# Attention phase: Q/K projections reworked chunk by chunk, with norm sums, score stages and transposes interleaved at a finer grain

A Trainium2 kernel in Tile, reviewed for correctness before it was run.

## The reference

~~~python
import math
import jax, jax.numpy as jnp
from jax import lax
import numpy as np
D_MODEL = 1024
BATCH = 1
SEQ = 1024
DEPTH = 2
DEC_BATCH = 8
DEC_SEQ = 1
PAST_LEN = 1024
PAGE_SIZE = 128
N_MIXERS = 2
N_A = (DEPTH + 1) // 2
N_B = DEPTH // 2
D_RNN = D_MODEL
LRU_BLOCKS = 4
LRU_BW = D_RNN // LRU_BLOCKS
LRU_C = 8.0
CONV_W = 4
N_HEADS = 16
N_KV = 4
GROUP = N_HEADS // N_KV
HEAD_DIM = 64
Q_DIM = N_HEADS * HEAD_DIM
KV_DIM = N_KV * HEAD_DIM
QKV_DIM = Q_DIM + 2 * KV_DIM
WINDOW = 128
BLOCK = WINDOW
D_FF = 4 * D_MODEL
RMS_EPS = 1e-6
NEG_INF = -1e30
kernel_name = "hybrid_rglru_swa_sink_decoder_step"
def rms_norm(x, g):
    xf = x.astype(jnp.float32)
    y = xf * lax.rsqrt(jnp.mean(xf * xf, axis=-1, keepdims=True) + RMS_EPS)
    return (y * g.astype(jnp.float32)).astype(x.dtype)
def causal_conv(x, prev, w, b):
    t = x.shape[1]
    xp = jnp.concatenate([prev.astype(x.dtype), x], axis=1)
    y = xp[:, 0:t] * w[0]
    for k in range(1, CONV_W):
        y = y + xp[:, k:k + t] * w[k]
    return y + b, xp[:, t:]
def rg_lru(x, h0, w_a, b_a, w_x, b_x, lam):
    n, t, _ = x.shape
    f32 = jnp.float32
    xf = x.astype(f32)
    xb = xf.reshape(n, t, LRU_BLOCKS, LRU_BW)
    r = jax.nn.sigmoid(jnp.einsum('ntkb,kbc->ntkc', xb, w_a.astype(f32)).reshape(n, t, D_RNN) + b_a.astype(f32))
    i = jax.nn.sigmoid(jnp.einsum('ntkb,kbc->ntkc', xb, w_x.astype(f32)).reshape(n, t, D_RNN) + b_x.astype(f32))
    log_a = -LRU_C * r * jax.nn.softplus(-lam.astype(f32))
    a = jnp.exp(log_a)
    u = jnp.sqrt(-jnp.expm1(2.0 * log_a)) * (i * xf)
    def step(h, au):
        a_t, u_t = au
        h = a_t * h + u_t
        return h, h
    h_last, hs = lax.scan(step, h0.astype(f32), (a.swapaxes(0, 1), u.swapaxes(0, 1)))
    return hs.swapaxes(0, 1).astype(x.dtype), h_last.astype(h0.dtype)
def recurrent_block(x, h0, conv_prev, w_in, conv_w, conv_b, w_a, b_a, w_x, b_x, lam, w_out):
    u = x @ w_in
    gate, xr = jnp.split(u, 2, axis=-1)
    xc, conv_new = causal_conv(xr, conv_prev, conv_w, conv_b)
    y, h_new = rg_lru(xc, h0, w_a, b_a, w_x, b_x, lam)
    return (y * jax.nn.gelu(gate)) @ w_out, h_new, conv_new
def qkv_heads(x, w_qkv, q_g, k_g):
    n, t, _ = x.shape
    q, k, v = jnp.split(x @ w_qkv, [Q_DIM, Q_DIM + KV_DIM], axis=-1)
    q = rms_norm(q.reshape(n, t, N_KV, GROUP, HEAD_DIM), q_g)
    k = rms_norm(k.reshape(n, t, N_KV, HEAD_DIM), k_g)
    v = v.reshape(n, t, N_KV, HEAD_DIM)
    return q, k, v
def alibi_slopes():
    h = jnp.arange(1, N_HEADS + 1, dtype=jnp.float32)
    return jnp.exp2(-8.0 * h / N_HEADS).reshape(N_KV, GROUP)
def sink_attention(q, k, v, dist, mask, sinks):
    s = jnp.einsum('...qkgd,...skd->...kgqs', q, k).astype(jnp.float32) * (HEAD_DIM ** -0.5)
    s = s - alibi_slopes()[:, :, None, None] * dist.astype(jnp.float32)
    s = jnp.where(mask, s, NEG_INF)
    sink = sinks.astype(jnp.float32).reshape(N_KV, GROUP)[:, :, None, None]
    m = jnp.maximum(jnp.max(s, axis=-1, keepdims=True), sink)
    e = jnp.exp(s - m)
    p = e / (jnp.sum(e, axis=-1, keepdims=True) + jnp.exp(sink - m))
    return jnp.einsum('...kgqs,...skd->...qkgd', p.astype(v.dtype), v)
def swa_prompt(x, w_qkv, q_g, k_g, sinks, w_out, w_buf):
    n, t, _ = x.shape
    nb = t // BLOCK
    q, k, v = qkv_heads(x, w_qkv, q_g, k_g)
    qb = q.reshape(n, nb, BLOCK, N_KV, GROUP, HEAD_DIM)
    def with_prev(z):
        zb = z.reshape(n, nb, BLOCK, N_KV, HEAD_DIM)
        prev = jnp.pad(zb, ((0, 0), (1, 0), (0, 0), (0, 0), (0, 0)))[:, :-1]
        return jnp.concatenate([prev, zb], axis=2)
    qi = jnp.arange(BLOCK)[:, None]
    si = jnp.arange(2 * BLOCK)[None, :]
    dist = qi + BLOCK - si
    key_pos = jnp.arange(nb)[:, None, None] * BLOCK + si[None] - BLOCK
    mask = (dist >= 0) & (dist < WINDOW) & (key_pos >= 0)
    o = sink_attention(qb, with_prev(k), with_prev(v), dist, mask[:, None, None], sinks)
    y = o.reshape(n, t, Q_DIM) @ w_out
    return y, k[:, t - w_buf:], v[:, t - w_buf:]
def swa_sample(x, k_cache, v_cache, w_qkv, q_g, k_g, sinks, w_out):
    n, s, _ = x.shape
    w_buf = k_cache.shape[1]
    q, k, v = qkv_heads(x, w_qkv, q_g, k_g)
    k_all = jnp.concatenate([k_cache.astype(k.dtype), k], axis=1)
    v_all = jnp.concatenate([v_cache.astype(v.dtype), v], axis=1)
    q_pos = PAST_LEN + jnp.arange(s)
    k_pos = jnp.concatenate([PAST_LEN - w_buf + jnp.arange(w_buf), q_pos])
    dist = q_pos[:, None] - k_pos[None, :]
    mask = (dist >= 0) & (dist < WINDOW)
    o = sink_attention(q, k_all, v_all, dist, mask, sinks)
    y = o.reshape(n, s, Q_DIM) @ w_out
    return y, k_all[:, s:], v_all[:, s:]
def sq_relu_mlp(x, w_up, w_down):
    return jnp.square(jax.nn.relu(x @ w_up)) @ w_down
def setup_inputs(seed: int = 0) -> dict:
    key = jax.random.key(seed)
    ks = jax.random.split(key, 24)
    f32 = jnp.float32
    w_buf = min(WINDOW, PAST_LEN)
    def nrm(k, shape, scale):
        return jax.random.normal(k, shape, f32) * scale
    u = jax.random.uniform(ks[15], (N_A, D_RNN), f32, minval=0.9, maxval=0.999)
    a_base = u ** (1.0 / LRU_C)
    lam = jnp.log(a_base) - jnp.log1p(-a_base)
    return {
        "x_prompt": nrm(ks[0], (BATCH, SEQ, D_MODEL), 1.0),
        "x_sample": nrm(ks[1], (DEC_BATCH, DEC_SEQ, D_MODEL), 1.0),
        "state_rglru_h": nrm(ks[2], (N_A, DEC_BATCH, D_RNN), 0.5),
        "state_rglru_conv": nrm(ks[3], (N_A, DEC_BATCH, CONV_W - 1, D_RNN), 1.0),
        "cache_swa_k": nrm(ks[4], (N_B, DEC_BATCH, w_buf, N_KV, HEAD_DIM), 1.0),
        "cache_swa_v": nrm(ks[5], (N_B, DEC_BATCH, w_buf, N_KV, HEAD_DIM), 1.0),
        "norm_mix_g": 1.0 + nrm(ks[6], (DEPTH, D_MODEL), 0.02),
        "norm_mlp_g": 1.0 + nrm(ks[7], (DEPTH, D_MODEL), 0.02),
        "lru_w_in": nrm(ks[8], (N_A, D_MODEL, 2 * D_RNN), D_MODEL ** -0.5),
        "lru_conv_w": nrm(ks[9], (N_A, CONV_W, D_RNN), CONV_W ** -0.5),
        "lru_conv_b": nrm(ks[10], (N_A, D_RNN), 0.01),
        "lru_w_a": nrm(ks[11], (N_A, LRU_BLOCKS, LRU_BW, LRU_BW), LRU_BW ** -0.5),
        "lru_b_a": nrm(ks[12], (N_A, D_RNN), 0.01),
        "lru_w_x": nrm(ks[13], (N_A, LRU_BLOCKS, LRU_BW, LRU_BW), LRU_BW ** -0.5),
        "lru_b_x": nrm(ks[14], (N_A, D_RNN), 0.01),
        "lru_lambda": lam,
        "lru_w_out": nrm(ks[16], (N_A, D_RNN, D_MODEL), D_RNN ** -0.5),
        "attn_w_qkv": nrm(ks[17], (N_B, D_MODEL, QKV_DIM), D_MODEL ** -0.5),
        "attn_q_norm": 1.0 + nrm(ks[18], (N_B, HEAD_DIM), 0.02),
        "attn_k_norm": 1.0 + nrm(ks[19], (N_B, HEAD_DIM), 0.02),
        "attn_sinks": nrm(ks[20], (N_B, N_HEADS), 0.5),
        "attn_w_out": nrm(ks[21], (N_B, Q_DIM, D_MODEL), Q_DIM ** -0.5),
        "mlp_w_up": nrm(ks[22], (DEPTH, D_MODEL, D_FF), D_MODEL ** -0.5),
        "mlp_w_down": nrm(ks[23], (DEPTH, D_FF, D_MODEL), 0.7 * D_FF ** -0.5),
    }
def reference(x_prompt, x_sample, state_rglru_h, state_rglru_conv, cache_swa_k, cache_swa_v,
              norm_mix_g, norm_mlp_g,
              lru_w_in, lru_conv_w, lru_conv_b, lru_w_a, lru_b_a, lru_w_x, lru_b_x, lru_lambda, lru_w_out,
              attn_w_qkv, attn_q_norm, attn_k_norm, attn_sinks, attn_w_out,
              mlp_w_up, mlp_w_down):
    n_p = x_prompt.shape[0]
    w_buf = cache_swa_k.shape[2]
    yp, ys = x_prompt, x_sample
    h_p_list, c_p_list, k_p_list, v_p_list = [], [], [], []
    h_s_list, c_s_list, k_s_list, v_s_list = [], [], [], []
    for layer in range(DEPTH):
        j = layer // N_MIXERS
        hp = rms_norm(yp, norm_mix_g[layer])
        hs = rms_norm(ys, norm_mix_g[layer])
        if layer % N_MIXERS == 0:
            params = (lru_w_in[j], lru_conv_w[j], lru_conv_b[j], lru_w_a[j], lru_b_a[j],
                      lru_w_x[j], lru_b_x[j], lru_lambda[j], lru_w_out[j])
            h0 = jnp.zeros((n_p, D_RNN), state_rglru_h.dtype)
            c0 = jnp.zeros((n_p, CONV_W - 1, D_RNN), hp.dtype)
            mp, h_p, c_p = recurrent_block(hp, h0, c0, *params)
            ms, h_s, c_s = recurrent_block(hs, state_rglru_h[j], state_rglru_conv[j], *params)
            h_p_list.append(h_p); c_p_list.append(c_p)
            h_s_list.append(h_s); c_s_list.append(c_s)
        else:
            mp, k_p, v_p = swa_prompt(hp, attn_w_qkv[j], attn_q_norm[j], attn_k_norm[j],
                                      attn_sinks[j], attn_w_out[j], w_buf)
            ms, k_s, v_s = swa_sample(hs, cache_swa_k[j], cache_swa_v[j], attn_w_qkv[j], attn_q_norm[j],
                                      attn_k_norm[j], attn_sinks[j], attn_w_out[j])
            k_p_list.append(k_p); v_p_list.append(v_p)
            k_s_list.append(k_s); v_s_list.append(v_s)
        yp = yp + mp
        ys = ys + ms
        yp = yp + sq_relu_mlp(rms_norm(yp, norm_mlp_g[layer]), mlp_w_up[layer], mlp_w_down[layer])
        ys = ys + sq_relu_mlp(rms_norm(ys, norm_mlp_g[layer]), mlp_w_up[layer], mlp_w_down[layer])
    return (yp, ys,
            jnp.stack(h_p_list), jnp.stack(c_p_list), jnp.stack(k_p_list), jnp.stack(v_p_list),
            jnp.stack(h_s_list), jnp.stack(c_s_list), jnp.stack(k_s_list), jnp.stack(v_s_list))
_drawn_inputs = setup_inputs
def setup_inputs(seed=0):
    import zlib
    import numpy as np
    out = dict(_drawn_inputs(seed))
    spreads = {}
    factors = {'norm_mlp_g': 2.911,
     'lru_b_a': 25.613,
     'lru_b_x': 8.0,
     'attn_q_norm': 45.392,
     'attn_k_norm': 7.856,
     'attn_sinks': 200.0}
    for name, (base, spread) in spreads.items():
        noise = np.random.default_rng([zlib.crc32(name.encode()), seed]).standard_normal(out[name].shape)
        drawn = base * np.exp(spread * noise) if base else spread * noise
        out[name] = __import__('jax').numpy.asarray(drawn.astype(out[name].dtype))
    for name, factor in factors.items():
        out[name] = (out[name] * factor).astype(out[name].dtype)
    return out
~~~

## The kernel before

This version passed the check below.

Parts that the change does not touch are left out, as marked.

~~~python
import math
from contextlib import ExitStack
import numpy as np
import concourse.bass as bass
import concourse.tile as tile
from concourse import mybir
from concourse._compat import with_exitstack
F32 = mybir.dt.float32
F32R = mybir.dt.float32r
AF = mybir.ActivationFunctionType
ALU = mybir.AluOpType
PSUM = bass.MemoryType.PSUM
P = 128
D = 1024
M8 = D // P
SEQ = 1024
NS = 8
NST = 52
T = SEQ + NS
CH = T // 3
NCH = 3
DFF = 4096
NB = SEQ // P
HALF = T // 2
CHUNKS = [range(0, 3), range(3, 6), range(6, 9), range(9, 12), range(12, 14)]
NSP = CHUNKS[-1][-1] + 1
RQ = 2 * P * max(len(c) for c in CHUNKS)
QT = T // 4
NPAIR = DFF // (2 * P)
EPS = 1e-6
MASKED = 256.0 * 1e30
SLOPES = [2.0 ** (-8.0 * (h + 1) / 16.0) for h in range(16)]
HEAD_PERM = [((2 * (t // 4) + u) * 4 + t % 4) for t in range(8) for u in range(2)]
VEC = {}
# ... lines 35 to 43 left out
NVEC = _off
C_DIST, C_ID, C_BLK = 0, 256, 384
NCONST = 512
LRU = [(s[0], int(s[1])) for s in (
    "c1 c0 x4 g0 c2 c3 r0 c4 x5 g1 c5 r1 x7 x6 g2 r2 c7 o5 c6 o0 o1 o3 g3 r3 o6 o2 o4 o7").split()]
@with_exitstack
def trunk(ctx: ExitStack, tc: tile.TileContext, I, O):
    nc = tc.nc
    pe, act, dve, pool, sp = nc.tensor, nc.scalar, nc.vector, nc.gpsimd, nc.sync
    cp = ctx.enter_context(tc.tile_pool(name="cp", bufs=1))
    ap = ctx.enter_context(tc.tile_pool(name="ap", bufs=33))
    wp = ctx.enter_context(tc.tile_pool(name="wp", bufs=12))
    rp = ctx.enter_context(tc.tile_pool(name="rp", bufs=2))
# ... lines 57 to 61 left out
    def swap_banks(name):
        open_banks.close()
        psum["pool"] = open_banks.enter_context(tc.tile_pool(name=name, bufs=8, space=PSUM, reuse_waits="tile"))
    swap_banks("p0")
    def swap_small(name, bufs):
        open_small.close()
        small["pool"] = open_small.enter_context(tc.tile_pool(name=name, bufs=bufs, reuse_waits="tile"))
# ... lines 69 to 73 left out
    def A(s="a"):
        return ap.tile([P, T], F32, tag="A", name=nm(s))
    def W(s="w"):
        return wp.tile([P, T], F32, tag="W", name=nm(s))
    def S(s="s"):
        return small["pool"].tile([P, CH], F32, tag="S", name=nm(s))
    BANKS = {"N": 1, "P": 3, "S": 2, "T": 1, "O": 1}
    ring = ["P", "P", "P", "S", "S", "T"]
    turn = [0]
    def B(tag=None):
# ... lines 84 to 86 left out
        return psum["pool"].tile([P, 512], F32, tag=tag, bufs=BANKS[tag], name=nm("b" + tag))
    def DB(tag):
        return psum["pool"].tile([P, 1024], F32, tag="D" + tag, bufs=2 if tag == "G" else 1, name=nm("bD"))
    def quarters(x):
        return x.rearrange("p (b c) -> p b c", b=2)
    def inner(d):
        return quarters(d)[:, :, 0:QT]
    def r_(x):
        return x.bitcast(F32R)
    def cs(c):
        return slice(c * CH, (c + 1) * CH)
    con = cp.tile([P, NCONST], F32, name="con")
    ones = cp.tile([P, P], F32, name="ones")
    pool.memset(ones, 1.0 / D)
    vec = cp.tile([P, NVEC], F32, name="vec")
    aux = cp.tile([P, CH], F32, name="aux")
# ... lines 103 to 114 left out
    def fetch(n):
        while len(raws) < min(n, len(units)):
            name, _, src, _ = units[len(raws)]
            if name[:2] == "dn":
                raws.append(small["pool"].tile([P, RQ], F32, tag="Q", name=nm("raw")))
            else:
                raws.append(rp.tile([P, T], F32, tag="R", name=nm("raw")))
# ... lines 122 to 130 left out
    loaded = {}
    def add_units(name, src, n, alloc=lambda j: W):
        for j in range(n):
            units.append((name, j, src[j], alloc(j)))
# ... lines 135 to 153 left out
    def ensure(k):
        while nloaded[0] <= min(k, len(units) - 1):
# ... lines 156 to 162 left out
            nloaded[0] += 1
    def unit(n, j, ahead=2):
        k = index[(n, j)]
        for _ in range(ahead):
# ... lines 167 to 169 left out
        return loaded.pop((n, j))
    def passes(w, x):
        (wh, wl), (xh, xl) = w, x
        return ((wh, xh), (wh, xl), (wl, xh))
    def mm_steps(outs, w, xs, chunks, col=lambda k: k * P, ks=None, alone=False):
        ks = ks or range(len(xs))
        first, final = (ks[0], ks[-1]) if alone else (0, len(xs) - 1)
        for k in ks:
# ... lines 178 to 181 left out
            yield
    def run(steps):
        for _ in steps:
            pass
    def mm_group(*args, **kw):
        run(mm_steps(*args, **kw))
    def banks3(tag=None):
        return [B(tag)[:, :CH] for _ in range(NCH)]
    def proj(w, xs, **kw):
        ps = banks3()
        mm_group(ps, w, xs, range(NCH), **kw)
        return ps
    def proj_many(ws, xs, evac):
        for c in range(NCH):
            for i, w in enumerate(ws):
# ... lines 197 to 225 left out
    last = {}
    def rstd_m2(ps, out=None, n=CH):
        r0, q = S("r0")[:, :n], S("q")[:, :n]
        act.activation(q, ps, AF.Ln, bias=eps)
# ... lines 230 to 235 left out
    def token_factors(ssq, out=None):
        ps = B("N")[:, :CH]
        with tc.high_priority():
            ssq.total(ps)
            return rstd_m2(ps, out)
    def norm_chunk(ssq, xs, gname, hs, c, engs=(dve, dve)):
        r = token_factors(ssq)
        for m in range(M8):
# ... lines 244 to 246 left out
    def pin_tables():
        tc.keep_in_program_order(act.preload_act_table_set("natural_log_exp_and_others"))
    def down_steps(w, srcs, xs, gname, hs, after=None, col=lambda m, k: k * P, early=0):
        for c in range(NCH):
            ssq = SumSq() if gname else None
# ... lines 252 to 322 left out
    class TokenOps:
# ... lines 324 to 348 left out
        def T2(self, e, o, j):
            dve.tensor_tensor(e[:, H1], o[:, H1], e[:, H0], ALU.subtract)
            return op_of(e[:, H1], A, HALF)
        def T1(self, e, o, j):
            return op_of(e[:, H0], A if j else W, HALF)
        def T4(self, e, o, j):
            dve.tensor_tensor(o[:, H0], o[:, H0], e[:, H1], ALU.subtract)
            return op_of(o[:, H0], A, HALF)
    BY = {1: ("A11", "B11"), 2: ("A12", "B21"), 3: ("S4", "B22"), 4: ("A22", "T4"),
          5: ("S1", "T1"), 6: ("S2", "T2"), 7: ("S3", "T3")}
    LOOK = 4
    LAST = {"tile": (24, 25, 26, 27), "split tile": (28, 31, 34, 38),
            "weights": (14, 15, 23, 24), "split weights": (19, 22, 53)}
    ORDER = (1, 2, 6, 7, 5, 4, 3)
    SOON = (8, 9, 10, 11, 12, 13, 15)
    PROG = [("up", q, i) for q in (0, 1) for i in (1, 2)] + [("up", q, i) for i in (3, 7, 6, 5, 4) for q in (0, 1)]
    PROG += [("up", q, i) for q in range(2, NPAIR) for i in ORDER]
    NUP = len(PROG)
    PROG += [("dn", b, i) for b in range(4 * len(CHUNKS)) for i in ORDER]
    SUMS = {"S1": ("A21", "A22", ALU.add), "S2": ("S1", "A11", ALU.subtract),
            "S3": ("A11", "A21", ALU.subtract), "S4": ("A12", "S2", ALU.subtract)}
    class PairWeights:
# ... lines 371 to 381 left out
        def source(self, key, name):
            kind, q = key
            if key not in self.src:
                n = f"{kind}{self.layer}"
                ensure(index[n, 2 * q + 1])
                x, y = loaded.pop((n, 2 * q)), loaded.pop((n, 2 * q + 1))
                w = P * (4 if kind == "up" else len(CHUNKS[q // 4]))
                self.src[key] = {"A21": x[:, 0:w], "A11": x[:, w:2 * w], "A12": y[:, 0:w], "A22": y[:, w:2 * w], "w": w}
            src = self.src[key]
# ... lines 391 to 399 left out
        def build(self, upto):
            while self.n < min(upto, len(self.builds)):
                key, name = self.builds[self.n]
                if name[0] == "+":
# ... lines 404 to 407 left out
                self.n += 1
        def take(self, n):
            kind, q, i = PROG[n]
            k = (kind, q), BY[i][0]
            self.build(self.builds.index(k) + 1)
            return self.ops.pop(k)
        def look(self, n):
            kind, q, i = PROG[n]
            if n < 2 * len(ORDER):
                upto = self.builds.index(((kind, q), BY[i][0])) + 1 + LOOK
            else:
                upto = self.builds.index(((kind, q), "A11")) + SOON[ORDER.index(i)]
            self.build(upto)
    def product(d, first, w, xs):
        n = len(xs)
        for j, (xh, xl) in enumerate(xs):
            for a, (wt, xt) in enumerate(((w[0], xh), (w[0], xl), (w[1], xh))):
                for b in range(2):
                    pe.matmul(d[:, 512 * b:512 * b + QT], lhsT=r_(wt[:, j * P:j * P + P]),
                              rhs=r_(xt[:, QT * b:QT * b + QT]),
                              start=first and j == 0 and a == 0, stop=j == n - 1 and a == 2,
                              skip_group_check=not first)
    def ahead_of_up(tok, pw, m):
        if 1 <= m <= 3:
# ... lines 432 to 437 left out
    PLACE = {n: slice(k * HALF, (k + 1) * HALF) for k, n in enumerate(("B11", "T3", "B21", "B22", "T1", "T2", "T4"))}
    class Ahead:
        def __init__(self, layer):
            self.sums = hsum[layer]
            self.left = {c: [(BY[i][1], p) for i in ORDER for p in ks] for c, ks in enumerate(CHUNKS)}
            self.ops = {c: {n: [] for n in PLACE} for c in range(len(CHUNKS))}
            self.raw = []
        def fetch(self, c, upto, step):
            done = 7 * len(CHUNKS[c]) - len(self.left[c])
            for _ in range(max(0, min(upto - done, len(self.left[c])))):
                name, p = self.left[c].pop(0)
                self.raw.append((step, c, name, load(self.sums[p][:, PLACE[name]], HALF)))
        def split(self, step):
            with tc.issue_after(last["copy"]):
                while self.raw and self.raw[0][0] <= step - (5 if self.raw[0][1] else 4):
                    _, c, name, t = self.raw.pop(0)
                    self.ops[c][name].append(op_at(*t))
    def sums_of(e, o, to):
        t = small["pool"].tile([P, T], F32, tag="U", name=nm("ts"))
        def put(k, x):
            act.dma_start(to[:, k * HALF:k * HALF + x.shape[1]], x)
        put(2, o)
        yield
        dve.tensor_tensor(t[:, H0], e[:, H1], e[:, H0], ALU.subtract)
        dve.tensor_tensor(e[:, H1], o[:, H1], e[:, H1], ALU.subtract)
        dve.tensor_tensor(t[:, H1], o[:, H1], t[:, H0], ALU.subtract)
        yield
        put(0, e)
        put(4, t)
        dve.tensor_tensor(o[:, H0], o[:, H0], t[:, H1], ALU.subtract)
        yield
        put(6, o[:, H0])
    xd = []
    def mlp_products(layer, tok, pw, r, spill, acc, gnext, after):
        ahead = Ahead(layer)
        hs, raw = [], []
        ws, wraw = [], []
        xs = xd
        xs[:] = [None] * M8
        st, stores = {}, []
        def spare(s):
            return rp.tile([P, T], F32, tag="R", name=nm(s))
# ... lines 480 to 483 left out
        def last_weights(j):
            t = rp.tile([P, T], F32, tag="R", name=nm("raw"))
            sp.dma_start(t[:, 0:D], I["w_dn"][layer][8 * len(CHUNKS) + j])
            return t
        for n, (kind, q, i) in enumerate(PROG):
            up = kind == "up"
            w, x = BY[i]
            if up and n in (1, 3, 5, 7, 9):
                tok.make(("B22", "T3", "T2", "T1", "T4")[n // 2])
            if n == 6:
                factors(rs.pop("late"), DB("Y"))
                swap_small(f"u{layer}", 3)
            if (kind, q, i) == ("up", NSP, 5):
                swap_small(f"q{layer}", 4)
            wt = pw.take(n)
            first = up and q < 2
            if i == 1:
                st[q] = {2: DB("X" if first and q == 1 else "Y"), "g": DB("G"),
                         "e": spare("he") if not up and q in range(2, 12) else A("he"), "o": A("ho")}
            z = st[q]
            alone = i in (1, 2, 7) or (i == 3 and first)
            if alone and i in (3, 7):
                z[i] = DB("Y" if first and q == 0 else "X")
            d = z["g"] if i in (1, 5, 6) else z[7] if i == 4 else z.get(i, z["g"])
            product(d, alone, wt, (tok if up else ahead).ops[x] if up else ahead.ops[q // 4][x])
            e, o, g = z["e"], z["o"], inner(z["g"])
            e0, e1, o0, o1 = [quarters(t[:, h]) for t in (e, o) for h in (H0, H1)]
# ... lines 511 to 522 left out
            ready = {4: "o", 3: "" if alone else "e", 5: "e" if 3 in z else ""}.get(i, "")
            if ready and up:
                t = z[ready]
                dve.scalar_tensor_tensor(t, t, 0.0, r, ALU.min, ALU.mult)
# ... lines 527 to 529 left out
            elif ready:
                m, t = 2 * (q % 4) + (ready == "o"), z[ready]
                if q < 4 * len(CHUNKS) - 4:
                    pool.dma_start(acc[m], t, accum_op=ALU.add)
                else:
                    pool.dma_start(t, acc[m], accum_op=ALU.add)
                    xs[m] = t
            if i == (4 if 3 in z else 3):
                if up and q < NSP:
                    stores.append(sums_of(e, o, hsum[layer][q]))
                del st[q]
            pw.look(n)
            for g in stores:
                next(g, None)
            if up and q == NPAIR - 1:
                k = ORDER.index(i)
                ahead.fetch(0, 3 * (k + 1), n)
                ahead.split(n)
            elif not up:
                c, k = q // 4, 7 * (q % 4) + ORDER.index(i)
                ahead.split(n)
                if c + 1 < len(CHUNKS):
                    ahead.fetch(c + 1, 11 * k // 20 if k <= 20 else 11 + 3 * (k - 20) // 2, n)
                k += 28 * (c - 3)
# ... lines 554 to 557 left out
                with tc.issue_after(last["copy"]):
                    if k in LAST["split tile"]:
                        hs.append(op_at(*raw.pop(0)))
                    if k in LAST["split weights"]:
                        ws.append(split_unit(wraw.pop(0), W, dve))
# ... lines 563 to 565 left out
        hn = [(A("hh"), A("hl")) for _ in range(M8)] if gnext else None
        run(down_steps(lambda m: ws, hs, xs, gnext, hn, after=after, col=lambda m, k: m * P, early=2))
        return hn
    def attention(hs):
        qg = cp.tile([P, 1], F32, name="qg")
        kg = cp.tile([P, 1], F32, name="kg")
        nsink = cp.tile([P, 16], F32, name="nsink")
        nsink_row = cp.tile([P, 1], F32, name="nsink_row")
# ... lines 574 to 582 left out
        den = [cp.tile([P, 4], F32, name=f"den{i}") for i in range(4)]
        dd = aux[:, 2 * P + 2 * NS:2 * P + 2 * NS + 4]
        def take_out(o):
            s, x = S("sq"), S("x")
            act.activation(s, o, AF.Square)
            act.copy(x, o)
            return s, x
        def k_norm(sx):
            s, x = sx
            st = B("N")[:, :CH]
            pe.matmul(st, lhsT=blk, rhs=s, start=True, stop=True)
            return x, rstd_m2(st)
        kst = {}
        qs = {}
        lower, upper = slice(0, P // 2), slice(P // 2, P)
        def parts(x):
            hi = S("hi")
            act.copy(r_(hi), x)
            dve.tensor_tensor(r_(x), x, hi, ALU.subtract)
            return hi, x
        sqs = {}
        def q_evac(t, c, o):
            p, i = divmod(t, 4)
            if c == 0:
                qs[t] = (A("q0"), A("q1"))
                sqs[t] = W("sq")
            act.activation(sqs[t][:, cs(c)], o, AF.Square)
            hi, lo = S("hi"), S("lo")
            act.copy(r_(hi), o)
            dve.tensor_tensor(r_(lo), o, hi, ALU.subtract)
            if c == 2:
                for u in range(2):
                    h = slice(64 * u, 64 * u + 64)
                    dve.tensor_copy(qblk[h, :, p, u, i], o[h, SEQ - 2 * CH:CH])
            for u, (own, other) in enumerate(((lower, upper), (upper, lower))):
                sp.dma_start(qs[t][u][own, cs(c)], hi[own, :])
                sp.dma_start(qs[t][u][other, cs(c)], lo[own, :])
        def q_factors(t):
            s, st = sqs.pop(t), B("N")[:, :2 * NB]
            for b in range(NB):
                pe.matmul(st[:, 2 * b:2 * b + 2], lhsT=s[:, b * P:b * P + P], rhs=con[:, C_BLK:C_BLK + P:64], start=True, stop=True)
            r = S("r")[:, :2 * NB]
            rstd_m2(st, r, 2 * NB)
            f = fac[:, t % 4]
            dve.tensor_scalar(f[:, 0], r.rearrange("p (b u) -> p b u", u=2), 0.0625, None, ALU.mult)
            dve.reciprocal(f[:, 1], f[:, 0])
        def k_evac(p, c, o):
            if c == 0:
                kst[p] = [(A("kh"), A("kl")) for _ in range(2)]
            x, r = k_norm(take_out(o))
            if c == 2:
                o = 2 * CH
                kout = S("kout")[:, :P + NS]
                dve.scalar_tensor_tensor(kout, x[:, SEQ - P - o:T - o], kg[:, 0:1], r[:, SEQ - P - o:T - o], ALU.mult, ALU.mult)
                sp.dma_start(O["k"][p], kout[:, :P])
                pool.tensor_copy(ks[:, p, :], kout[:, P:P + NS])
            dve.scalar_tensor_tensor(x, x, qg[:, 0:1], r, ALU.mult, ALU.mult)
            for n, x in enumerate(parts(x)):
                for u, own in enumerate((lower, upper)):
                    for half in (lower, upper):
                        sp.dma_start(kst[p][u][n][half, cs(c)], x[own, :])
        done = {("q", 0), ("k", 0)}
        def proj_steps(tag, w, evac):
            ps = banks3("P")
            for k in range(M8):
                for a, (wt, xt) in enumerate(passes(w, hs[k])):
                    for c in range(NCH):
                        pe.matmul(ps[c], lhsT=r_(wt[:, k * P:k * P + P]), rhs=r_(xt[:, cs(c)]),
                                  start=(k == 0 and a == 0), stop=(k == M8 - 1 and a == 2))
                    yield
            yield from evac(ps)
            done.add(tag)
        def q_out(t):
            def f(ps):
                for c in range(NCH):
                    q_evac(t, c, ps[c])
                yield
                yield
                q_factors(t)
                yield
            return f
        def k_out(p):
            def f(ps):
                for c in range(NCH):
                    k_evac(p, c, ps[c])
                    yield
            return f
        v_tiles = [W("vt") for _ in range(2)]
        vnew = tc.dram_tile([2, D], F32, name="vnew")
        def vblk(b, p):
            h = b // 4
            o = (b % 4) * 256 + p * P
            return v_tiles[h][:, o:o + P]
        def v_proj():
            w = [unit("v", 0, 1), unit("v", 1, 1)]
            def mms(o, sl):
                n = 0
                for k in range(M8):
                    wh, wl = w[k // 4]
                    xh, xl = hs[k]
                    ws = slice((k % 4) * 256, (k % 4) * 256 + 256)
                    for xt, wt in ((xh, wh), (xh, wl), (xl, wh)):
                        pe.matmul(o, lhsT=r_(xt[:, sl]), rhs=r_(wt[:, ws]), start=(n == 0), stop=(n == 3 * M8 - 1))
                        n += 1
            for b2 in range(NB // 2):
                ps = B("S")
                for j in range(2):
                    b = 2 * b2 + j
                    mms(ps[:, j * 256:j * 256 + 256], slice(b * P, b * P + P))
                act.copy(v_tiles[b2 // 2][:, (b2 % 2) * 512:(b2 % 2) * 512 + 512], ps)
                if b2 == 3:
# ... lines 694 to 701 left out
        bias2 = A("bias")
        ses = [W("se"), W("se")]
        ses = [x[:, h * 514:h * 514 + 514].rearrange("p (u k) -> p u k", u=2) for x in ses for h in range(2)]
        ohl = {}
        od = [[tc.dram_tile([P, SEQ], F32, name=f"od{t}{n}") for n in "hl"] for t in range(4)]
        STEPS = [(t + u, b) for t in range(0, 8, 2) for b in range(NB) for u in range(2)]
        J1 = 49
        osm = aux[:, CH - 8 * NS:CH].rearrange("p (t n) -> p t n", t=8)
        live = {}
        def heads(t):
            p, i = divmod(t, 4)
            return [(2 * p + u) * 4 + i for u in range(2)]
        def stage_a(j):
            t, b = STEPS[j]
            p, i = divmod(t, 4)
            se, dn, s = ses[j % 4], den[j % 4], B("S")
            hd = heads(t)
            pool.tensor_copy(se[:, :, 256], nsink[:, hd[0]:hd[1] + 1:4])
            k0 = max(b - 1, 0) * P
            n = P if b == 0 else 2 * P
            for u in range(2):
                for a, y in enumerate(kst[p][u]):
                    pe.matmul(s[:, u * 256:u * 256 + 256], lhsT=r_(qs[t][u][:, b * P:b * P + P]), rhs=r_(y[:, k0:k0 + 256]),
                              start=(a == 0), stop=(a == 1))
            for u in range(2):
                o = (j % 2) * 512 + u * 256 + 256
                pool.tensor_scalar(bias2[:, o - n:o], distM[:, 256 - n:256], fac[:, t % 4, 1, b, u:u + 1], SLOPES[hd[u]],
                                   ALU.mult, ALU.mult)
            for u in range(2):
                o = (j % 2) * 512 + u * 256 + 256
                dve.tensor_tensor_reduce(
                    se[:, u, 256 - n:256], s[:, u * 256:u * 256 + n], bias2[:, o - n:o],
                    scale=fac[:, t % 4, 0, b, u:u + 1], scalar=nsink[:, hd[u]:hd[u] + 1], op0=ALU.add, op1=ALU.min, accum_out=dn[:, u:u + 1])
                act.activation(se[:, u, 256 - n:257], se[:, u, 256 - n:257], AF.Exp, scale=-1.0,
                               bias=dn[:, u:u + 1], accum_out=dn[:, 2 + u:3 + u])
                dve.reciprocal(dn[:, 2 + u:3 + u], dn[:, 2 + u:3 + u])
                e = se[:, u, 256 - n:256]
                pool.tensor_scalar(e, e, dn[:, 2 + u:3 + u], 0.0, ALU.mult, ALU.add)
        def stage_b(j):
            t, b = STEPS[j]
            se, pt = ses[j % 4], B("T")
            first = 1 if b == 0 else 0
            for u in range(2):
                for h in range(first, 2):
                    pe.transpose(pt[:, h * 256 + u * P:h * 256 + u * P + P], se[:, u, h * P:h * P + P], ident)
            if j % 2 == 0:
                live["pt", j // 2] = W("pt")
            src = pt[:, 256 * first:512].rearrange("p (x q) -> p x q", q=P)
            dst = live["pt", j // 2][:, 512 * first:D].rearrange("p (x t q) -> p x t q", t=2, q=P)[:, :, t % 2, :]
            (act.copy if t % 2 else dve.tensor_copy)(dst, src)
        def stage_c(g):
            t, b0 = STEPS[4 * g]
            p = t // 4
            op = B("O")
            for n in range(2):
                y = live.pop(("pt", 2 * g + n))
                b = b0 + n
                first = 1 if b == 0 else 0
                o = op[:, n * 256:n * 256 + 256]
                for h in range(first, 2):
                    x = vblk(b - 1 + h, p)
                    for u in range(2):
                        r = slice(64 * u, 64 * u + 64)
                        pe.matmul(o[r, :], lhsT=x[:, r], rhs=y[:, (2 * h + u) * 256:(2 * h + u) * 256 + 256],
                                  start=h == first, stop=h == 1, tile_position=(0, 64 * u))
            dst = slice(b0 * P, (b0 + 2) * P)
            for u in range(2):
                src = op.rearrange("p (b t q) -> p b t q", b=2, t=2)[:, :, u, :]
                x = [S("o")[:, 0:2 * P] for _ in range(2)] if t < 4 else [y[:, dst] for y in ohl[t + u]]
                hi, lo = [y.rearrange("p (b q) -> p b q", b=2) for y in x]
                last["o"] = act.copy(r_(hi), src).ins
                dve.tensor_tensor(r_(lo), src, hi, ALU.subtract)
                if t < 4:
                    for d, y in zip(od[t + u], x):
# ... lines 776 to 796 left out
        def samples():
            sb = S("ssb")
            act.activation(sb[:, :P], qrow, AF.Square, scale=4.0)
            st = B("N")
            pe.matmul(st[:, 0:1], lhsT=sb[:, :P], rhs=ones[:, 0:1], start=True, stop=True)
            r = S("r")[:, :1]
            rstd_m2(st[:, 0:1], r, 1)
# ... lines 804 to 806 left out
            dve.tensor_scalar(qrow, qrow, V("qg"), None, ALU.mult)
            yield
            st = B("N")
            for n in range(NS):
                for p in range(2):
                    o = n * 16 + p * 8
                    pe.matmul(st[:, o:o + 8], lhsT=kc[p][:, n, :], rhs=qblk[:, n, p, :, :].rearrange("p u i -> p (u i)"),
                              start=True, stop=True)
                    yield
            dve.tensor_copy(sb[:, :P], st[:, :P])
            st2 = B("N")
            pe.transpose(st2[:, :P], sb[:, :P], ident)
            z = zs[0]
            dve.tensor_scalar(z[:, 129:257], z[:, 129:257], dd[:, 3:4], -1.0, ALU.mult, ALU.mult)
# ... lines 821 to 823 left out
            e = S("e")
            act.activation(e[:, 0:P + 1], z[:, 0:P + 1], AF.Exp, scale=-1.0, bias=dd[:, 0:1], accum_out=dd[:, 1:2])
            dve.reciprocal(dd[:, 1:2], dd[:, 1:2])
            dve.tensor_scalar(e[:, 0:P], e[:, 0:P], dd[:, 1:2], None, ALU.mult)
            st3 = B("N")
            pe.transpose(st3[:, :P], e[:, :P], ident)
            dve.tensor_copy(sb[:, P:2 * P], st3[:, :P])
            yield from range(8)
            st4 = B("N")
            for n in range(NS):
                for p in range(2):
                    o = n * 16 + p * 8
                    pe.matmul(st4[:, o:o + 8], lhsT=vc[n // 4][:, n % 4, p * P:p * P + P], rhs=sb[:, P + o:P + o + 8],
                              start=True, stop=True)
                    yield
            dve.tensor_copy(sb[:, :P], st4[:, :P])
            sv = sb[:, :P].rearrange("p (n q u i) -> p n q u i", n=NS, q=2, u=2)
            for t in range(8):
                p, i = divmod(t, 4)
                for u in range(2):
                    h = slice(64 * u, 64 * u + 64)
                    dve.tensor_copy(osm[h, t, :], sv[h, :, p, u, i])
        with tc.issue_after(last["c0"]):
            wk, wq = unit("k", 0, 1), unit("q", 0, 1)
        proj_many([wk, wq], hs, lambda i, c, o: (q_evac if i else k_evac)(0, c, o))
        v_proj()
        q_factors(0)
        def filler():
            for t in range(1, 8):
                if t == 4:
                    yield from proj_steps(("k", 1), unit("k", 1, 1), k_out(1))
                yield from proj_steps(("q", t), unit("q", t, 1 if t < 7 else 0), q_out(t))
        def load_o(t, sl):
            if t not in ohl:
                ohl[t] = (A("oh"), A("ol"))
            for x, d in zip(ohl[t], od[t]):
                sp.dma_start(x[:, sl], d[:, sl])
        def between(m, c):
            if c < 0 or (m, c) == (3, 0):
                need(m + 1)
            if m >= 4 and c == 0:
                need(min(m + 2, M8))
            if (m, c) == (6, 0):
                load_cache()
            if (m, c) == (1, 1):
                side.append(samples())
            if (m, c) == (0, 2):
                for t in range(8):
                    split_act_dve(ohl[t][0], ohl[t][1], osm[:, t, :], slice(SEQ, T))
        side = []
        fill = filler()
        def take(n):
            for _ in range(n):
                next(fill, None)
        NJ = 8 * NB
        AHEAD, T0, T1, TF, J0, TW = 3, 24, 7, 3.9, 46, 2.4
        take(T0)
        for j in range(AHEAD):
            stage_a(j)
            take(T1)
        took = 0
        for j in range(NJ):
            if j + AHEAD < NJ:
                while ("q", STEPS[j + AHEAD][0]) not in done:
                    take(1)
                stage_a(j + AHEAD)
            r, j1 = (TF, 0) if j < J0 else (TW, J1)
            n = max(0, int((j + 1 - j1) * r) - int((j - j1) * r)) if j < J0 or j >= J1 else 0
            take(n // 2)
            if j and j % 4 == 0:
                stage_c(j // 4 - 1)
            stage_b(j)
            take(n - n // 2)
            if j == J0:
                run(fill)
                for t in range(4):
                    load_o(t, cs(0))
            if j in (35, 47):
                for t in (4, 5) if j == 35 else (6, 7):
                    ohl[t] = (A("oh"), A("ol"))
            if J0 <= j < J0 + 4:
                ensure(index["wo1", j - J0])
            if j == J0 + 2:
                srcs = [ohl[t] for t in range(8)]
                r1 = A("rt")
                rs["r1"] = r1
                xs, need, fill = out_proj("wo1", srcs, spill, "g_mlp1", r1, spill1, before=between, after=ahead(1),
                                          early=(4, 5, 0, 1, 2, 3))
                for t in range(4):
                    load_o(t, cs(1))
            if j == 52:
                for t in range(4):
                    load_o(t, slice(2 * CH, SEQ))
        stage_c(NJ // 4 - 1)
        for _ in fill:
            for s in side:
                next(s, None)
        return xs
    warm, wo = S("warm"), B("N")
    pool.memset(warm[:, :P], 1.0)
    for _ in range(18):
        pe.matmul(wo[:, :P], lhsT=warm[:, :P], rhs=warm[:, :P], start=True, stop=True)
    pin_tables()
    xs = [A("x") for _ in range(M8)]
    fetch(1)
    for c in range(NCH):
        for m in range(M8):
            sp.dma_start(xs[m][:, cs(c)], I["xT"][m][:, cs(c)])
        if c == 0:
            fetch(3)
        if c == 1:
            fetch(4)
    hs = [(A("hh"), A("hl")) for _ in range(M8)]
    gw = 4 * M8
    dve.tensor_scalar(vec[:, :gw], vec[:, :gw], -0.5, None, ALU.mult)
    ensure(0)
    rx = A("rt")
    for c in range(NCH):
        for m in range(M8):
            x, (hi, lo), g = xs[m][:, cs(c)], hs[m], V("g_mix0", m)
            act.activation(r_(hi[:, cs(c)]), x, AF.Copy, scale=g)
            dve.scalar_tensor_tensor(r_(lo[:, cs(c)]), x, g, hi[:, cs(c)], ALU.mult, ALU.subtract)
            if c == 0 and m == 3:
                ensure(1)
        if c == 0:
# ... lines 949 to 952 left out
        if c == 0:
            act.copy(r_(ones), ones)
        token_factors(ssq, rx[:, cs(c)])
        if c == 0:
            ensure(3)
    sp.dma_start(con, I["con"])
    st = cp.tile([P, M8, NST], F32, name="st")
# ... lines 960 to 963 left out
    sp8 = cp.tile([P, M8], F32, name="sp8")
# ... lines 965 to 976 left out
    dve.scalar_tensor_tensor(sp8, sp8, 1.0, with_z, ALU.add, ALU.mult)
    dve.tensor_scalar(with_e, lam, -1.0, 0.0, ALU.mult, ALU.max)
    dve.scalar_tensor_tensor(sp8, sp8, 2.0, with_e, ALU.mult, ALU.add)
    dve.tensor_scalar(sp8, sp8, 8.0, None, ALU.mult)
# ... lines 981 to 1002 left out
    def xr_stage(m):
        for c, o in enumerate(proj(unit("in", 8 + m, 3), hs)):
            conv_evac(m, c, o)
    def xr_first():
        ws = [unit("in", 8 + m, 3 - m) for m in range(4)]
        proj_many(ws, hs, conv_evac)
    rr = {}
    def gates(kb):
        w = unit("gate", kb, 3)
        xk = [xcs[2 * kb], xcs[2 * kb + 1]]
        for mm in range(2):
            for g, b in ((0, "ba"), (1, "bx")):
                ps = proj(w, xk, col=lambda k: k * 512 + g * 256 + mm * P)
                o = A("ri")
                with tc.high_priority():
                    for c in range(NCH):
                        act.activation(o[:, cs(c)], ps[c], AF.Sigmoid, bias=V(b, 2 * kb + mm))
                rr[2 * kb + mm, g] = o
    def recur(kb):
# ... lines 1022 to 1032 left out
        for m in ms:
            r, t = rr[m, 0], ys[m]
            for c in range(NCH):
                a2 = S("a2")
                act.activation(a2, r[:, cs(c)], AF.Square)
# ... lines 1038 to 1048 left out
    def gate_out(m):
        ps = proj(unit("in", m, 3 if ("o", m) != LRU[-1] else 0), hs)
        y = ys.pop(m)
        for c in range(NCH):
            g = S("g")
            dve.tensor_tensor(g, ps[c], rx[:, cs(c)], ALU.mult)
# ... lines 1055 to 1080 left out
    r0 = A("rt")
    xs, need, steps = out_proj("wo0", gl, I["xT"], "g_mlp0", r0, spill0, before=lambda m, c: need(m + 1), after=ahead(0))
    run(steps)
    def keep(m, c):
        act.dma_start(spill[m][:, cs(c)], xd[m][:, cs(c)])
    hs = mlp(0, r0, spill0, "g_mix1", keep)
    attention(hs)
    def store(m, c):
        sp.dma_start(O["y"][m][:, cs(c)], xd[m][:, cs(c)])
    mlp(1, rs["r1"], spill1, None, store)
_OUT_SHAPES = {
# ... lines 1092 to 1117 left out
def _down_units(w):
    out = []
    for ks in CHUNKS:
        b = _pair_blocks(w[2 * P * ks[0]:2 * P * (ks[-1] + 1)])
        out.append(np.concatenate([b, np.zeros((len(b), P, D - b.shape[2]), b.dtype)], 2))
    rest = w[2 * P * NSP:]
    return np.concatenate(out + [rest.reshape(len(rest) // P, P, D)])
def _layout(a):
    f = lambda n: np.asarray(a[n])
    out = {}
    x = np.concatenate([f("x_prompt")[0], f("x_sample")[:, 0]], 0)
# ... lines 1129 to 1140 left out
    def put(n, v):
        o, w = VEC[n]
        vec[:, o:o + w] = v
    cols = lambda v: v.reshape(M8, P).T
    put("g_mix0", cols(f("norm_mix_g")[0]))
    put("g_mix1", cols(f("norm_mix_g")[1]))
# ... lines 1147 to 1154 left out
    put("qg", np.tile(f("attn_q_norm")[0], 2)[:, None])
    put("kg", np.tile(f("attn_k_norm")[0], 2)[:, None])
# ... lines 1157 to 1165 left out
    h = f("state_rglru_h")[0].reshape(NS, M8, P).transpose(2, 1, 0)
    gap = lambda n: np.zeros((P, M8, n), np.float32)
    out["states"] = np.concatenate([conv, gap(11), h, gap(9)], 2)
    kc = f("cache_swa_k")[0][:, 1:]
# ... lines 1170 to 1172 left out
def _build(arrays):
    import concourse.bacc as bacc
    nc = bacc.Bacc("TRN2", target_bir_lowering=False, num_devices=1)
    I = {n: nc.dram_tensor(n, a.shape, mybir.dt.from_np(a.dtype), kind="ExternalInput").ap() for n, a in arrays.items()}
    O = {n: nc.dram_tensor("o_" + n, s, F32, kind="ExternalOutput").ap() for n, s in _OUT_SHAPES.items()}
# ... lines 1178 to 1201 left out
~~~

## The change

The change keeps the tensor engine fed during attention by issuing each remaining Q/K projection one token chunk at a time, so each PSUM bank is evacuated while the next chunk multiplies. The per-head norm sums (`q_factors`) become a generator spread over the following projection, and the K normalisation is deferred by one step. `stage_a` is split into two pieces that, with filler steps, are threaded between the transposes of `stage_b`. `stage_b` alternates between the P and T banks until the projections end. The lead-in `T0` is halved so that attention starts sooner.

~~~diff
--- before.py
+++ after.py
@@ -620,17 +620,19 @@
         def q_factors(t):
             s, st = sqs.pop(t), B("N")[:, :2 * NB]
             for b in range(NB):
                 pe.matmul(st[:, 2 * b:2 * b + 2], lhsT=s[:, b * P:b * P + P], rhs=con[:, C_BLK:C_BLK + P:64], start=True, stop=True)
+                yield
             r = S("r")[:, :2 * NB]
             rstd_m2(st, r, 2 * NB)
             f = fac[:, t % 4]
             dve.tensor_scalar(f[:, 0], r.rearrange("p (b u) -> p b u", u=2), 0.0625, None, ALU.mult)
             dve.reciprocal(f[:, 1], f[:, 0])
+            done.add(("q", t))
         def k_evac(p, c, o):
             if c == 0:
                 kst[p] = [(A("kh"), A("kl")) for _ in range(2)]
-            x, r = k_norm(take_out(o))
+            x, r = k_norm(o)
             if c == 2:
                 o = 2 * CH
                 kout = S("kout")[:, :P + NS]
                 dve.scalar_tensor_tensor(kout, x[:, SEQ - P - o:T - o], kg[:, 0:1], r[:, SEQ - P - o:T - o], ALU.mult, ALU.mult)
@@ -640,34 +642,29 @@
             for n, x in enumerate(parts(x)):
                 for u, own in enumerate((lower, upper)):
                     for half in (lower, upper):
                         sp.dma_start(kst[p][u][n][half, cs(c)], x[own, :])
-        done = {("q", 0), ("k", 0)}
-        def proj_steps(tag, w, evac):
-            ps = banks3("P")
-            for k in range(M8):
-                for a, (wt, xt) in enumerate(passes(w, hs[k])):
-                    for c in range(NCH):
-                        pe.matmul(ps[c], lhsT=r_(wt[:, k * P:k * P + P]), rhs=r_(xt[:, cs(c)]),
+            if c == 2:
+                done.add(("k", p))
+        done = {("k", 0)}
+        LATE = 1
+        def proj_steps(w, evac, sums):
+            late = None
+            for c in range(NCH):
+                o = B("P")[:, :CH]
+                for k in range(M8):
+                    for a, (wt, xt) in enumerate(passes(w, hs[k])):
+                        pe.matmul(o, lhsT=r_(wt[:, k * P:k * P + P]), rhs=r_(xt[:, cs(c)]),
                                   start=(k == 0 and a == 0), stop=(k == M8 - 1 and a == 2))
+                    if (c, k) > (0, LATE):
+                        next(sums, None)
                     yield
-            yield from evac(ps)
-            done.add(tag)
-        def q_out(t):
-            def f(ps):
-                for c in range(NCH):
-                    q_evac(t, c, ps[c])
-                yield
-                yield
-                q_factors(t)
-                yield
-            return f
-        def k_out(p):
-            def f(ps):
-                for c in range(NCH):
-                    k_evac(p, c, ps[c])
-                    yield
-            return f
+                    if k == 0 and late:
+                        late()
+                late = evac(c, o)
+            yield
+            if late:
+                late()
         v_tiles = [W("vt") for _ in range(2)]
         vnew = tc.dram_tile([2, D], F32, name="vnew")
         def vblk(b, p):
             h = b // 4
@@ -722,12 +719,13 @@
             for u in range(2):
                 for a, y in enumerate(kst[p][u]):
                     pe.matmul(s[:, u * 256:u * 256 + 256], lhsT=r_(qs[t][u][:, b * P:b * P + P]), rhs=r_(y[:, k0:k0 + 256]),
                               start=(a == 0), stop=(a == 1))
-            for u in range(2):
                 o = (j % 2) * 512 + u * 256 + 256
                 pool.tensor_scalar(bias2[:, o - n:o], distM[:, 256 - n:256], fac[:, t % 4, 1, b, u:u + 1], SLOPES[hd[u]],
                                    ALU.mult, ALU.mult)
+                if u == 0:
+                    yield
             for u in range(2):
                 o = (j % 2) * 512 + u * 256 + 256
                 dve.tensor_tensor_reduce(
                     se[:, u, 256 - n:256], s[:, u * 256:u * 256 + n], bias2[:, o - n:o],
@@ -736,15 +734,18 @@
                                bias=dn[:, u:u + 1], accum_out=dn[:, 2 + u:3 + u])
                 dve.reciprocal(dn[:, 2 + u:3 + u], dn[:, 2 + u:3 + u])
                 e = se[:, u, 256 - n:256]
                 pool.tensor_scalar(e, e, dn[:, 2 + u:3 + u], 0.0, ALU.mult, ALU.add)
-        def stage_b(j):
+            yield
+        def stage_b(j, between):
             t, b = STEPS[j]
-            se, pt = ses[j % 4], B("T")
+            se, pt = ses[j % 4], B("PT"[j % 2] if j < J0 else "T")
             first = 1 if b == 0 else 0
-            for u in range(2):
-                for h in range(first, 2):
-                    pe.transpose(pt[:, h * 256 + u * P:h * 256 + u * P + P], se[:, u, h * P:h * P + P], ident)
+            blocks = [(u, h) for u in range(2) for h in range(first, 2)]
+            for x, (u, h) in enumerate(blocks):
+                pe.transpose(pt[:, h * 256 + u * P:h * 256 + u * P + P], se[:, u, h * P:h * P + P], ident)
+                for y in between[x::len(blocks)]:
+                    next(y, None)
             if j % 2 == 0:
                 live["pt", j // 2] = W("pt")
             src = pt[:, 256 * first:512].rearrange("p (x q) -> p x q", q=P)
             dst = live["pt", j // 2][:, 512 * first:D].rearrange("p (x t q) -> p x t q", t=2, q=P)[:, :, t % 2, :]
@@ -844,16 +845,24 @@
                     h = slice(64 * u, 64 * u + 64)
                     dve.tensor_copy(osm[h, t, :], sv[h, :, p, u, i])
         with tc.issue_after(last["c0"]):
             wk, wq = unit("k", 0, 1), unit("q", 0, 1)
-        proj_many([wk, wq], hs, lambda i, c, o: (q_evac if i else k_evac)(0, c, o))
+        proj_many([wk, wq], hs, lambda i, c, o: q_evac(0, c, o) if i else k_evac(0, c, take_out(o)))
         v_proj()
-        q_factors(0)
         def filler():
+            sums = q_factors(0)
+            def k1_evac(c, o):
+                sx = take_out(o)
+                def f():
+                    run(sums)
+                    k_evac(1, c, sx)
+                return f
             for t in range(1, 8):
                 if t == 4:
-                    yield from proj_steps(("k", 1), unit("k", 1, 1), k_out(1))
-                yield from proj_steps(("q", t), unit("q", t, 1 if t < 7 else 0), q_out(t))
+                    yield from proj_steps(unit("k", 1, 1), k1_evac, sums)
+                yield from proj_steps(unit("q", t, 1 if t < 7 else 0), lambda c, o, t=t: q_evac(t, c, o), sums)
+                sums = q_factors(t)
+            yield from sums
         def load_o(t, sl):
             if t not in ohl:
                 ohl[t] = (A("oh"), A("ol"))
             for x, d in zip(ohl[t], od[t]):
@@ -875,26 +884,26 @@
         def take(n):
             for _ in range(n):
                 next(fill, None)
         NJ = 8 * NB
-        AHEAD, T0, T1, TF, J0, TW = 3, 24, 7, 3.9, 46, 2.4
+        AHEAD, T0, T1, TF, J0, TW = 3, 12, 7, 3.9, 46, 2.4
         take(T0)
         for j in range(AHEAD):
-            stage_a(j)
+            run(stage_a(j))
             take(T1)
         took = 0
         for j in range(NJ):
+            ahead_a = iter(())
             if j + AHEAD < NJ:
                 while ("q", STEPS[j + AHEAD][0]) not in done:
                     take(1)
-                stage_a(j + AHEAD)
+                ahead_a = stage_a(j + AHEAD)
             r, j1 = (TF, 0) if j < J0 else (TW, J1)
             n = max(0, int((j + 1 - j1) * r) - int((j - j1) * r)) if j < J0 or j >= J1 else 0
-            take(n // 2)
             if j and j % 4 == 0:
                 stage_c(j // 4 - 1)
-            stage_b(j)
-            take(n - n // 2)
+            mix = [ahead_a, fill, ahead_a] + [fill] * max(0, n - 1)
+            stage_b(j, mix[:4 + max(0, n - 2)] if n else [ahead_a, ahead_a])
             if j == J0:
                 run(fill)
                 for t in range(4):
                     load_o(t, cs(0))
~~~

## The check

The check is the build for the chip, then a run in the instruction-level simulator with its race detector on. The run must end, and the outputs must be finite and agree with the reference within bounds. The ways it can end:

A. it passes
B. a data race: two accesses to the same memory (SBUF, PSUM or DRAM) that nothing orders, a PSUM bank conflict among them
C. a semaphore race: a wait that different increments can meet, or an increment or clear that is not ordered with a wait and can change what the wait sees
D. deadlock or hang: instructions wait on each other for ever, whether the build finds the cycle, the simulator stops, or the run times out
E. NaN or inf turns up in an output or on the way
F. wrong values: finite, but they differ from the reference by more than the check allows
G. a read of memory that was never written or still holds another tile's data, or an access out of bounds
H. the build refuses the kernel: no space, an operand or instruction that the hardware rules do not allow, or a check of the builder such as low-precision accumulation
I. the chip stops the program with an error

## The review, before the run

**Lead-in order, the least trusted place.** `take(T0)` with `T0 = 12` is followed by `run(stage_a(j)); take(T1)` for j = 0, 1, 2. This prologue has no `not in done` guard; only the main loop has one.

Trace of the filler:
- A projection now yields 24 times (3 chunks × 8 k) plus once at the end.
- During q1, `next(sums)` starts at (c, k) = (0, 2). `q_factors(0)` needs nine calls and finishes at (1, 2), which is take 11. `stage_a(0)` at take 12 is therefore safe.
- `STEPS[1]` is `(1, 0)`, so `stage_a(1)` belongs to t = 1 and is issued after 12 + 7 = 19 takes.
- q1 is then only at (2, 2). `q_factors(1)` is not created until take 26 and finishes in q2 at (1, 2), which is take 36.

`qs[1]` exists by then: its chunk 0 is evacuated at take 9 and b = 0 needs columns 0:128 only. Python raises no KeyError. However, `fac[:, t % 4, 1, b, u:u + 1]` and `scale=fac[:, t % 4, 0, b, u:u + 1]` are read for t = 1 before anything in the attention phase writes them.

Tile orders accesses as the code issues them, so the later write becomes a WAR successor of these reads. It does not supply them. In the old version `T0 = 24`, and `q_factors(1)` was issued at take 27, before `stage_a(1)` at take 31. The main loop's guard at j = 0 brings the count to 36 before `stage_a(3)`, so only `stage_a(1)` is hit. That is heads 1 and 5, tokens 0..127.

**What the early read sees.** The definition of `fac` is left out. Its size is 4·2·8·2 = 128 columns. `qblk` is also 128 columns, so `fac` probably shares `aux` with it. `aux` is declared outside attention at chunk width, so it probably carries finite values from an earlier phase. Those give a finite but wrong scale and bias; the subtracted minimum keeps the exponentials bounded. If the bytes were never written, the simulator's NaN reaches `y`.

**PSUM slots.** N 1 + P 3 + S 2 + T 1 + O 1 = 8 banks. In issue order at most one open projection bank and one `pt` hold P, against three slots. `B("PT"[j % 2] if j < J0 else "T")` stops using P before the output projection begins.

**N bank.** `q_factors` keeps its tile open over nine calls. The K path calls `run(sums)` before `k_evac`, so `k_norm` never asks for N while the sums are open. `sums` is exhausted when q4 reuses it, and `next(sums, None)` tolerates that.

**Accumulation groups.** Each P bank now holds one group, started at k = 0, a = 0. In the S bank, group u = 0 is complete before u = 1 starts. Transposes go to other banks.

**Generators.** `mix` has n + 2 entries, and the strided slices of `between` consume all of them for two or four blocks. Both halves of `stage_a` are therefore always issued.

**SBUF rings.** For W: two weight pairs 4, `sq` 2, `v_tiles` 2, `ses` 2, `pt` 2, which makes 12 of 12. K1 takes its A tiles near take 86, about j = 12, after the readers of q0 have been issued. q4 follows near take 109. `fac[:, 0]` is overwritten near take 136, long after t = 0 is finished. The S count is hidden, but live sets stay short.

**Reuse of `se` and `bias2`.** `stage_a(j + 3)` writes `ses[(j + 3) % 4]`, last used by `stage_b(j - 1)`, which was issued earlier. `bias2` halves alternate, and Tile tracks both.

**Numerics.** The accumulation order per output is unchanged: k outer, passes inner.

The one open fault is the unguarded `stage_a(1)`. Its symptom depends on what the factor columns held.

Chances: A 4%, B 1%, C 1%, D 4%, E 30%, F 45%, G 13%, H 1%, I 1%.
Forecast: F

## The result

The version read memory that it had not written, or went out of bounds.

~~~text
RuntimeError: Attempt to read data for sbuf tensor aux_77 (id: 9) accessed memory that's uninitialized
~~~

## The repair

A later version passed the same check. Against the failing version:

~~~diff
--- before.py
+++ after.py
@@ -879,21 +879,23 @@
             if (m, c) == (0, 2):
                 for t in range(8):
                     split_act_dve(ohl[t][0], ohl[t][1], osm[:, t, :], slice(SEQ, T))
         side = []
         fill = filler()
         def take(n):
             for _ in range(n):
                 next(fill, None)
         NJ = 8 * NB
-        AHEAD, T0, T1, TF, J0, TW = 3, 12, 7, 3.9, 46, 2.4
+        AHEAD, T0, T1, TF, J0, TW = 3, 24, 3, 3.7, 46, 2.4
         take(T0)
         for j in range(AHEAD):
+            while ("q", STEPS[j][0]) not in done:
+                take(1)
             run(stage_a(j))
             take(T1)
         took = 0
         for j in range(NJ):
             ahead_a = iter(())
             if j + AHEAD < NJ:
                 while ("q", STEPS[j + AHEAD][0]) not in done:
                     take(1)
                 ahead_a = stage_a(j + AHEAD)
~~~

## Why

The fault is a read of the norm factors for t = 1 placed ahead of the code that writes them. The lines are the lead-in:

`take(T0)`, then `for j in range(AHEAD):` with `run(stage_a(j))` and `take(T1)`, where `T0` is 12 and `T1` is 7. This loop asks nothing of `done`.

Counting takes after the change:
- `proj_steps` yields at each of 3 × 8 values of (c, k) and once at the end, so q1 uses takes 1 to 25.
- `next(sums, None)` runs from (0, 2) on. `q_factors(0)` needs nine calls: eight yields and the factor writes. Those calls are takes 3 to 11, so `stage_a(0)` after take 12 finds its factors written.
- `sums = q_factors(t)` for t = 1 is reached in take 26. Its nine calls are takes 28 to 36, during q2.
- `STEPS[1]` is `(1, 0)`, and `stage_a(1)` runs after 12 + 7 = 19 takes. It reads `fac[:, t % 4, 1, b, u:u + 1]` in the `pool.tensor_scalar`, and `scale=fac[:, t % 4, 0, b, u:u + 1]` in the reduction.

Those reads therefore stand 17 takes before the only shown write of the t = 1 factors. Tile keeps the read ahead of the later write, because that is the order of the code. The write to `fac[:, 0]` for t = 0 covers other columns and does not help. The simulator refused the read and named `aux_77`.

That `fac` is a view into `aux` is inferred, since its definition is left out. It fits the numbers: `dd` starts at column `2 * P + 2 * NS`, and `fac` and `qblk` take 128 columns each. The other visible views of `aux`, `dd` and `osm`, are used in `samples` and in `between(m, c)`, which the change does not touch.

Before the change the lead-in was unguarded too, but its constants sufficed. `q_factors(0)` ran directly, and `q_factors(1)` was issued at take 27, ahead of `stage_a(1)` after 24 + 7 = 31 takes. Spreading the sums over the next projection moved the write to take 36, and halving `T0` moved the read to 19.

In the repair, the cure is `while ("q", STEPS[j][0]) not in done:` with `take(1)` in the lead-in. `done.add(("q", t))` stands after both factor writes, so the guard advances the filler until they are in the code. This is a real cure, not a silenced check: at j = 1 it advances from take 27 to take 36 and only then issues `stage_a(1)`.

The new constants are not the cure. `T0 = 24` and `T1 = 3` alone would put `stage_a(1)` after 27 takes, still before 36. Restoring the old 24 and 7 would give 31, also too early. By the same count the guard with 12 and 7 kept would also hold `stage_a(1)` until take 36; that is not run. `TF = 3.7` only changes the filler rate in the main loop, whose own guard already covers `stage_a(3)` onward.

The message does not name the instruction that raised the error. Nor does it print the columns or the loop trip.

## On a chip

It would do harm on a chip: `stage_a(1)` would use whatever SBUF held in those columns as scale and bias factor, giving wrong attention for heads 1 and 5 on tokens 0..127 unless they happened to hold the right factors. This rests on the order of the code alone; no chip run is shown, and nothing shown says what those bytes would hold.

## The review in hindsight

The review found the cause and counted it correctly: "only `stage_a(1)` is hit", with the read after take 19 and the write at take 36. It then chose F instead of G, giving G 13%.

The step that went wrong was: "`aux` is declared outside attention at chunk width, so it probably carries finite values from an earlier phase." That was a guess from a tile's place and width. The visible code has no write to `aux` before attention; its visible uses are `dd` and `osm`. Lines that might have held an earlier use are left out, so it could not be settled, but an established read before the only visible write should have made G the first choice.

A second slip was "If the bytes were never written, the simulator's NaN reaches `y`." The run stopped with an error at the read itself, before any output could show NaN. In this run the unwritten bytes ended in a refused read, not in E.

## What to carry to other kernels

When work is turned into a generator and spread over later steps, recount where its last write falls and compare it with every consumer, including the prologue that precedes the guarded main loop. When the order of the work changes, a lead-in that was correct only through its constants needs the same readiness guard as the loop, or constants recounted against the new order. Once a read is shown to precede its only visible write, treat the bytes as unwritten unless a line shows an earlier write. A write to a neighbouring slice of the same tile does not count.
